# A change to a kernel

A Trainium2 kernel in raw Bass. Each change is traced through the code before it is run; then its result is given, and at the end why.

## The inputs

From the reference program:

~~~python
D_MODEL = 1024
BATCH = 1
SEQ = 1024
DEPTH = 2
GRID_W = 64
CTX_LEN = 256
D_MIX = 1024
HEAD_DIM = 64
EPS = 1e-6
A_GROUPS = 4
A_WIDTH = A_GROUPS * HEAD_DIM
CHUNK = 128
B_HEADS = 8
B_KV_HEADS = 2
B_GROUP = B_HEADS // B_KV_HEADS
B_WIDTH = B_HEADS * HEAD_DIM
B_KV_WIDTH = B_KV_HEADS * HEAD_DIM
Q_BLOCK = 128
ATTN_SCALE = HEAD_DIM ** -0.5
ROPE_THETA = 10000.0
HALF_ROT = HEAD_DIM // 2
ROPE_FREQS = HALF_ROT // 2
C_HEADS = 4
C_WIDTH = C_HEADS * HEAD_DIM
M_CHUNK = 128
F_BIAS_LO = 3.0
F_BIAS_HI = 6.0
SPLIT_SIZES = (A_WIDTH, A_WIDTH, A_WIDTH,
               B_WIDTH, B_KV_WIDTH, B_KV_WIDTH, B_WIDTH,
               C_WIDTH, C_WIDTH, C_WIDTH, C_WIDTH, C_WIDTH, 4 * C_HEADS)
D_IN = 3 * A_WIDTH + 2 * B_WIDTH + 2 * B_KV_WIDTH + 5 * C_WIDTH + 4 * C_HEADS
DEPTH_2 = 1
GLA_HEADS = 4
GLA_DK = 128
GLA_DV = 256
GLA_RANK = 16
GLA_TAU = 16.0
GLA_CHUNK = 64
GLA_QK = GLA_HEADS * GLA_DK
GLA_V = GLA_HEADS * GLA_DV
RET_HEADS = 4
RET_DK = 128
RET_DV = 256
def setup_inputs(seed=0):
    out = dict(first_inputs(seed))
    for name, value in second_inputs(seed + 1).items():
        if name != "x":
            out[name + "_2"] = value
    return out
def setup_inputs(seed=0):
    import zlib
    import numpy as np
    out = dict(_drawn_inputs(seed))
    spreads = {}
    factors = {'b_s': 8.0,
     'g_q': 8.0,
     'g_k': 8.0,
     'g_head': 5.52,
     'b_router_group_2': 3.547,
     'b_router_expert_2': 3.763}
    for name, (base, spread) in spreads.items():
        noise = np.random.default_rng([zlib.crc32(name.encode()), seed]).standard_normal(out[name].shape)
        drawn = base * np.exp(spread * noise) if base else spread * noise
        out[name] = __import__('jax').numpy.asarray(drawn.astype(out[name].dtype))
    for name, factor in factors.items():
        out[name] = (out[name] * factor).astype(out[name].dtype)
    return out
~~~

## The kernel

This version passes the check below. Parts that the changes do not touch are left out, as marked.

~~~python
from contextlib import ExitStack
import numpy as np
import concourse.bass as bass
from concourse import mybir
F32 = mybir.dt.float32
I32 = mybir.dt.int32
U32 = mybir.dt.uint32
ALU = mybir.AluOpType
ACT = mybir.ActivationFunctionType
AX = mybir.AxisListType.X
NC_T = 2
NL_T = 8
# ... lines 13 to 22 left out
class Signal:
    def __init__(self, sem, step):
        self.sem, self.step, self.n, self.at, self.counted = sem, step, 0, {}, False
    def by(self, *key):
        self.n += self.step
        assert self.at.setdefault(key, self.n) == self.n, key
        return self.sem, self.step
    def of(self, *key):
        return self.sem, (self.at[key] if self.counted else self.at.get(key, 1))
# ... lines 32 to 38 left out
    def seq(self, e, ins):
        self.n += 1
        ins.then_inc(self.sem, 1)
        e.wait_ge(self.sem, self.n)
# ... lines 43 to 51 left out
def bc(ap, n):
    return ap.unsqueeze(len(ap.shape)).broadcast_to(list(ap.shape) + [n])
# ... lines 54 to 56 left out
def mm(e, out, pairs):
    n = len(pairs)
    for i, (l, r) in enumerate(pairs):
        ins = e.matmul(out, l, r, start=(i == 0), stop=(i == n - 1))
# ... lines 61 to 63 left out
        ins = e.transpose(o, i, idn)
    return ins
def tile(t):
    return slice(t * 128, (t + 1) * 128)
# ... lines 68 to 71 left out
        self.arena, self.at = arena, 0
# ... lines 73 to 84 left out
def lockstep(units):
    units = list(units)
    while units:
        units = [u for u in units if next(u, units) is not units]
def rounds(units):
    units = list(units)
    while units:
        units = [u for u in units if next(u, units) is not units]
# ... lines 93 to 102 left out
class Blocks:
    def __init__(self, key, banks, cols, sets, rows, sums, first, dst, temps):
        self.key, self.banks, self.cols, self.sets, self.temps = key, banks, cols, sets, temps
        self.rows, self.sums, self.first, self.dst = rows, sums, first, dst
    def order(self):
# ... lines 108 to 114 left out
def staggered(units):
    before = None
    for u in units:
        for x in (u, before, u, before):
            if x is not None:
                next(x, None)
        before = u
    next(before, None)
    next(before, None)
def program(nc, I, out):
    with ExitStack() as ctx:
        arena = ctx.enter_context(nc.sbuf_tensor("arena", [128, ARENA], F32))
        psum = ctx.enter_context(nc.psum_tensor("psum", [128, 8, 512], F32))
# ... lines 128 to 134 left out
        def signal(name, step=1):
            s = Signal(ctx.enter_context(nc.semaphore(name)), step)
            every.append(s)
            return s
        def own(name):
            s = Own(ctx.enter_context(nc.semaphore(name)))
            every.append(s)
# ... lines 142 to 144 left out
        P = [psum[:, i, :] for i in range(8)]
# ... lines 146 to 151 left out
        vo, ao, go = own("vector_step"), own("scalar_step"), own("gpsimd_step")
# ... lines 153 to 162 left out
        ident, ones, sel4, bsel, small = al(128), al(128), al(4, 128), al(128), al(64)
        eps = small[:, 40:41]
        wslot_at = al.at
        wslot = [al(4096) for _ in range(3)]
        w_in_ = [landed(f"weights_landed{i}") for i in range(3)]
        MODs, MOD2 = [al(24, 2), al(24, 2)], al(48, 2)
        cvec, ctmp = al(2, 8, 2), al(8, 2)
        badd = [al(24), al(24), al(48)]
# ... lines 171 to 177 stand in the diff
            wseq += [("spare",)] if l == 0 else []
            wseq += [("ada",) + a for a in ada_later(l)]
            wseq += [("in", l, 4), ("in", l, 6), ("out", l, 0), ("out", l, 1)]
        wseq += [("gla", 0), ("gla", 1), ("gg", 0), ("gla", 2), ("gla", 3), ("gg", 2)]
        wseq += [("bg", 0), ("bgm", 0), ("bg", 1), ("ret", 0), ("bgm", 1), ("rg", 0)]
        wseq += [(n, h) for h in range(1, 4) for n in ("ret", "rg")]
# ... lines 184 to 186 left out
        wat = {name: n % 3 for n, name in enumerate(wseq)}
# ... lines 188 to 190 left out
        def weight(name, cols):
            return wslot[wat[name]][:, 0:8 * cols].rearrange("p (k n) -> p k n", k=8)
        def load_w(e, name, src, cols, freed=None):
            if freed is not None:
                e.wait_ge(*freed)
            e.dma_start(weight(name, cols), src).then_inc(*w_in_[wat[name]].by(name))
        def w_ready(name):
            return w_in_[wat[name]].of(name)
        proj, turned, prod = signal("pe_projected"), signal("pe_turned"), signal("pe_multiplied")
        acop, aexp, arst = signal("a_copied"), signal("a_exponentials"), signal("a_rstd")
        vsta, vcop, vmul = signal("v_statistics"), signal("v_copied"), signal("v_products")
        gmul = signal("g_products")
# ... lines 203 to 226 left out
        def pe_block(e, f, n, i):
            pair, wk, w, T = f.sets[n]
            x0, x1 = f.rows(pair)
            S, c = f.sums(pair), f.cols
# ... lines 231 to 236 left out
            if i == 1:
                e.wait_ge(*w_ready(wk))
# ... lines 239 to 267 left out
        def pe_blocks(e, f):
            for n, i in f.order():
                pe_block(e, f, n, i)
                yield
        def a_block_first(e, f, n):
# ... lines 273 to 275 left out
            e.activation(f.temps[0], P[f.banks[0]][:, 0:f.cols], ACT.Copy).then_inc(*bcop.by(f.key, n, 1))
        def a_block_corner(e, f, n):
            e.wait_ge(*part.of(f.key, n, 2))
            e.activation(f.dst(e, n, 11), P[f.banks[0]][:, 0:f.cols], ACT.Copy).then_inc(*bcop.by(f.key, n, 11))
        def v_blocks(e, f, ns):
            c = f.cols
# ... lines 282 to 304 left out
        def v_weight_sums(e, wk, w, T, plain, freed=None):
            c = w.shape[2] // 2
            lo, hi, L, R = slice(0, 4), slice(4, 8), slice(0, c), slice(c, 2 * c)
            e.wait_ge(*w_ready(wk))
# ... lines 309 to 328 left out
        def g_row_units(e, f, pair, freed):
            x0, x1 = f.rows(pair)
            S, lo, hi = f.sums(pair), slice(0, 4), slice(4, 8)
            def free(i):
                if freed is not None:
# ... lines 334 to 347 left out
        def sp_setup(e):
            for n, (dst, src) in enumerate(((cvec[:, 0], I["c"]), (cvec[:, 1], I["c2"]), (ident, I["k_ident"]),
                                            (gns[:, 0, :], I["g_norm"][0]), (gns[:, 1, :], I["g_norm"][1]),
                                            (gns[:, 2, :], I["norm_mix"]), (nf, I["norm_ffn"]), (badd[0], I["b_ada"][0]),
                                            (badd[1], I["b_ada"][1]), (badd[2], I["b_ada2"]))):
                e.dma_start(dst, src).then_inc(*(cv_in if n < 2 else const_in).by(n))
                if n == 1:
                    load_w(e, ("ada", 0, 0), I["w_ada"][0][0], 512)
            load_w(e, ("ada", 0, 1), I["w_ada"][0][1], 512)
            load_w(e, ("ada", 0, 2), I["w_ada"][0][2], 512)
        def const_ready():
            return const_in.sem, 16 * 8
        def v_setup(e):
            e.memset(eps, 1e-6).then_inc(*vmul.by("eps"))
            e.memset(ones, 1.0).then_inc(*vmul.by("ones"))
# ... lines 363 to 365 left out
            for i in range(2):
# ... lines 367 to 369 left out
                e.tensor_tensor(cvec[:, i], cvec[:, i], ctmp, ALU.mult).then_inc(*vmul.by("silu", i))
        def a_setup(e):
            e.wait_ge(*cv_in.of(1))
            e.wait_ge(*vmul.of("eps"))
            for i in range(2):
                if i:
                    e.wait_ge(*vmul.of("silu", 0))
                e.activation(ctmp, cvec[:, i], ACT.Exp, scale=-1.0).then_inc(*aexp.by("silu", i))
# ... lines 378 to 386 left out
        def g_pad(e, n, pad):
            go.seq(e, e.memset(pad, 0.0))
            e.wait_ge(*vmul.of("silu", 0 if n < 2 else 1))
            e.tensor_copy(pad.rearrange("p a (b x) -> p a b x", b=4)[:, :, :, 0:2],
                          cvec[:, 0 if n < 2 else 1].rearrange("p (a b) v -> p a b v", a=2)).then_inc(*gmul.by("pad", n))
        def pad_of(pad, k):
            return pad[:, k // 4, 32 * (k % 4):32 * (k % 4) + 32]
        def pe_ada(e, n, g, pad, bank):
            w = weight(("ada", n, g), 512)
            e.wait_ge(*w_ready(("ada", n, g)))
            e.wait_ge(*gmul.of("pad", 1 if (n, g) in ((0, 4), (0, 5)) else n))
            for s in range(2):
                for j in range(4):
# ... lines 400 to 405 stand in the diff
                e.wait_ge(*turned.of("ada", *ada_before(n, g)))
            e.tensor_copy(mrow, bank.rearrange("p (j c) -> p j c", j=4)).then_inc(*vcop.by("ada", n, g))
        def a_ada_row(e, n, g, mrow, bank):
            e.wait_ge(*proj.of("ada", n, g))
            if ada_before(n, g):
                e.wait_ge(*turned.of("ada", *ada_before(n, g)))
            e.activation(mrow, bank.rearrange("p (j c) -> p j c", j=4), ACT.Copy).then_inc(*acop.by("ada", n, g))
        def pe_ada_turn(e, n, g, mrow, bank, copied):
            e.wait_ge(*copied.of("ada", n, g))
            turn(e, [(bank[:, tile(j)], mrow[:, j, :]) for j in range(4)], ident).then_inc(*turned.by("ada", n, g))
        def v_ada_mod(e, n, g, bank):
            dst = (MODs[0], MODs[1], MOD2)[n]
            e.wait_ge(*turned.of("ada", n, g))
            d_ = dst[:, 4 * g:4 * g + 4, :]
            vo.seq(e, e.tensor_reduce(d_, bank.rearrange("p (a j x) -> p a x j", a=4, j=4)[:, :, 0:2, :], AX, ALU.add))
            e.tensor_tensor(d_, d_, bc(badd[n][:, 4 * g:4 * g + 4], 2), ALU.add).then_inc(*vmul.by("ada", n, g))
        al.at = top
# ... lines 423 to 427 left out
        al.at = keep + 18212
        n_ss = al(NT)
        bc1, bu2, bu3 = al(256), al(256), al(256)
        al.at = keep + 9252
        bT, bS = [al(3, 4, 256)], al(4, 4, 128)
        bT.append(al(3, 4, 256))
        assert al.at <= keep + 18212
        def rows(l, t):
# ... lines 436 to 438 left out
        def sp_rows_in(e):
            for t in range(NT):
                if t == 3:
                    load_w(e, ("ada", 0, 3), I["w_ada"][0][3], 512, proj.of("ada", 0, 0))
                    load_w(e, ("in", 0, 1), I["w_in"][1][0], 512, proj.of("ada", 0, 1))
                if t == 5:
                    load_w(e, ("in", 0, 0), I["w_in"][0][0], 512, proj.of("ada", 0, 2))
                e.dma_start(Y[:, t, :], rows(0, t)).then_inc(*rows_in[t].by("in", 0))
        def pe_ada0(e):
            e.wait_ge(*const_ready())
            e.wait_ge(*vmul.of("ones"))
# ... lines 450 to 465 left out
        def v_am(e, l):
            M = mod_of(l)
            e.wait_ge(*vmul.of("ada", l, (3, 5, 11)[l]))
            vo.seq(e, e.tensor_scalar(AM, M[:, 8:16, :], 1.0, None, ALU.add))
            e.tensor_tensor(AM, AM, bc(gns[:, l, :], 2), ALU.mult).then_inc(*vmul.by("am", l))
        def mod_of(l):
            return (MODs[0], MODs[1], MOD2)[l]
# ... lines 473 to 514 left out
        al.at = keep
# ... lines 516 to 523 left out
        def sp_gm(e, l):
# ... lines 525 to 528 left out
            load_w(e, ("in", l, 2), I["w_in"][2][l], 512, proj.of("ada", 0, 3) if l == 0 else proj.of("out", 0, NT - 1, 1))
        def pe_gm_tile(e, l, t):
            w0, w1 = weight(("in", l, 0), 512), weight(("in", l, 1), 512)
            full = t in tiles_of(l)
            c0 = 0 if full else 256
            if t == 0:
                e.wait_ge(*w_ready(("in", l, 1)))
# ... lines 536 to 544 left out
            if full:
                if t == tiles_of(l)[0]:
                    e.wait_ge(*w_ready(("in", l, 0)))
# ... lines 548 to 556 left out
        def gm_blocks(l):
            def rows(p):
# ... lines 559 to 579 left out
            sets = [(p, ("in", l, g), weight(("in", l, g), 512), parts(bT[g])) for p in range(1, NT // 2) for g in range(2)]
            return Blocks(("gm", l), (0, 1, 2, 3), 256, sets, rows, sums, first, dst, (bc1, bu2, bu3))
# ... lines 582 to 697 left out
        def v_gm_tile(e, l, t):
# ... lines 699 to 736 left out
            m = vo.did(e.tensor_tensor(v4, v4, bc(st[:, 0:4], 64), ALU.subtract))
# ... lines 738 to 745 left out
            e.tensor_tensor(v4, v4, bc(st[:, 4:8], 64), ALU.mult).then_inc(*vmul.by("gmn", l, t))
# ... lines 747 to 758 left out
            e.tensor_tensor(q4, P[4 + t % 2][:, 0:256].rearrange("p (g d) -> p g d", g=4), bc(bsT, 64), ALU.add
# ... lines 760 to 764 left out
        def v_gm(e, l):
            f = gm_blocks(l)
            if l == 0:
# ... lines 768 to 771 left out
                e.wait_ge(*turned.of("ada", 0, 3))
            gates, units = [v_weight_sums(e, ("in", l, g), weight(("in", l, g), 512), parts(bT[g]),
# ... lines 774 to 821 left out
        al.at = keep
# ... lines 823 to 839 left out
        def qk_last(l, kind):
            return max(n for n, k in enumerate(qk_sets(l)) if k[0] == kind)
# ... lines 842 to 848 left out
        def k_before(l, t, step):
            order = [u for p in k_order(l) for u in (2 * p, 2 * p + 1)]
            i = order.index(t) - step
            return order[i] if i >= 0 else None
        def k_slot(l, t):
            return 2 * (k_order(l).index(t // 2) % 2) + t % 2
        def z_before(l, t):
            order = [qk_pair(l, n) for n, k in enumerate(qk_sets(l)) if k[0] == "z"]
            i = order.index(t // 2)
            return 2 * order[i - 1] + t % 2 if i else None
# ... lines 859 to 880 left out
        def qk_blocks(l):
            sets, m = qk_sets(l), len(qk_pairs(l))
            pair = {gen: qk_pairs(l)[j] for kind, j, gen in sets}
            def rows(gen):
# ... lines 885 to 899 left out
            def dst(e, n, q):
# ... lines 901 to 906 left out
                if kind == "z":
                    if z_before(l, t) is not None and t // 2 != late_z(l):
# ... lines 909 to 913 left out
            return Blocks(("qk", l), (0, 1, 6, 7), 256,
                          [(gen, ("in", l, GROUP[kind]), weight(("in", l, GROUP[kind]), 512), qk_T(l, kind)) for kind, j, gen in sets],
                          rows, sums, first, dst, (bc1, bu2, bu3))
        def v_qk_weights(e, l, kind):
            if kind == "z":
                e.wait_ge(*gm_freed(l, 1))
            return v_weight_sums(e, ("in", l, GROUP[kind]), weight(("in", l, GROUP[kind]), 512), qk_T(l, kind), None,
# ... lines 921 to 948 left out
        def pe_qk_turns(e, l, n):
            for p in turns_in(l, n)[0]:
                for t in (2 * p, 2 * p + 1):
                    e.wait_ge(*vcop.of("kdup", l, t))
                    if k_before(l, t, 2) is not None:
# ... lines 954 to 987 left out
        def a_gate(e, l, kind, t):
            x, y = gate_of(l, kind, t)
            gate_whole(e, l, kind, t)
            order = [(k, u) for k, j, gen in qk_sets(l) if k != "q" for u in (2 * qk_pairs(l)[j], 2 * qk_pairs(l)[j] + 1)]
            older = [g for g in order[:order.index((kind, t))] if g[1] % 2 == t % 2]
# ... lines 993 to 1027 left out
        def g_qk(e, l, first):
            f = qk_blocks(l)
            N = len(f.sets)
            def square(t, kind):
# ... lines 1032 to 1043 left out
                elif k_before(l, t, 2) is not None:
                    e.wait_ge(*vmul.of("qk", l, k_before(l, t, 2), "k"))
                e.tensor_tensor(qk_squares(l, t, kind), x_, x_, ALU.mult).then_inc(*gmul.by("sq", l, t, kind))
            def rotate(t, kind):
# ... lines 1048 to 1056 left out
                if older is not None:
# ... lines 1058 to 1062 left out
            for n in range(1, N + 1):
# ... lines 1064 to 1066 left out
                if gen is not None and n > 1:
# ... lines 1068 to 1104 left out
        def v_qk(e, l, sums):
# ... lines 1106 to 1117 left out
            def scaled(ts, kind):
                for t in ts:
                    x3, y3, st, n = xyz(t, kind)
                    e.wait_ge(*arst.of("qk", l, t, kind))
                    e.tensor_tensor(x3, x3, bc(st, 64), ALU.mult).then_inc(*vsta.by("qks", l, t, kind))
# ... lines 1123 to 1141 left out
            def doubled(ts):
                for t in ts:
# ... lines 1144 to 1146 left out
                    if k_before(l, t, 4) is not None:
# ... lines 1148 to 1198 left out
                    v_gate_out(e, l, kind, t)
                for _ in new:
                    pass
        al.at = mark
        Pm, PT, sts = al(2, 2 * T), al(7, 512), al(6, 8)
        mrow1, Of, pad1 = KV[:, 0:4, 0:128], KV[:, 4:8, 0:128], KV[:, 8:10, 0:128]
        att2 = sel4[:, 0, :].rearrange("p (r d) -> p r d", r=2)
        S5 = psum[:, 0:5, :].rearrange("p b n -> p (b n)")
        def att_units(l):
            return [(t, h) for t in tiles_of(l) for h in range(0, 8, 2)]
# ... lines 1209 to 1218 stand in the diff
            freed = [done[0]] + ([done[1], late] if l == 0 else [late, done[1]])
            later = ada_later(l)
            for i, a in enumerate(later):
                load_w(e, ("ada",) + a, ada_src(*a), 512, freed[i] if i < 3 else proj.of("ada", *later[i - 3]))
            load_w(e, ("in", l, 4), I["w_in"][4][l], 512, proj.of("ada", *later[-3]))
            load_w(e, ("in", l, 6), I["w_in"][6][l], 272, proj.of("ada", *later[-2]))
            load_w(e, ("out", l, 0), I["w_out"][l][0], 512, proj.of("ada", *later[-1]))
# ... lines 1226 to 1237 left out
        def pe_att(e, l):
# ... lines 1239 to 1249 left out
            def values(u, gs):
                t, h = units[u]
                ng = att_tiles(l, u) // 2
                for g in gs:
                    if g >= ng:
                        continue
                    e.wait_ge(*copied_P(l, u, g))
                    if g == 0 and ada_free:
                        e.wait_ge(*ada_free.pop())
                    elif g == 0 and u:
                        e.wait_ge(*acop.of("values", l, u - 1))
                    for j in range(2):
                        ins = e.matmul(P[7][64 * j:64 * j + 64, 0:256],
                                       KV[:, 2 * g + j, 128 + 64 * (h // 4):192 + 64 * (h // 4)],
# ... lines 1264 to 1270 stand in the diff
                turn(e, [(P[6][:, tile(r)], Of[:, 2 * (u % 2) + r, :]) for r in range(2)], ident).then_inc(*turned.by("values", l, u))
                bank_free[1] = vmul.of("att", l, u)
            for u in range(len(units) + 3):
                if u < len(units):
                    t, h = units[u]
# ... lines 1276 to 1286 left out
                            e.wait_ge(*prod.of("scores", l, u, 0, T))
                        ins = e.matmul(att_scores(l, u, r)[:, a_:b_], qT[64 * r:64 * r + 64, h // 2, tile(t)],
                                       kT[64 * r:64 * r + 64, h // 4, a_:b_], start=True, stop=True)
                        if (r, b_) in ((0, T), (0, n - 256), (1, 256), (1, T)) or n < T:
                            ins.then_inc(*prod.by("scores", l, u, r, b_))
                if u == 0:
                    for who in ("v", "a", "g"):
                        e.wait_ge(*met[who].of(("qk", l)))
                v, w = u - 1, u - 2
                ng = att_tiles(l, v) // 2 if 0 <= v < len(units) else 0
                if ng:
                    e.wait_ge(*aexp.of("att", l, v, 0))
                for gs, ws in (((0, 1), (0, 1, 2)), ((2, 3), (3, 4))):
                    for g in gs:
                        if g < ng:
                            turn_P(v, g)
                    if 0 <= w < len(units):
                        values(w, ws)
                if ng > 4:
# ... lines 1306 to 1320 stand in the diff
                if u < len(units):
                    st = sts[:, u % 6, :]
                    if att_tiles(l, u) == NT:
                        e.wait_ge(*prod.of("scores", l, u, 1, T))
                        vo.seq(e, e.tensor_reduce(st[:, 3:4], S5[:, 1536:2560], AX, ALU.max))
                        e.wait_ge(*prod.of("scores", l, u, 0, 1024))
# ... lines 1327 to 1346 left out
                if x >= 0:
# ... lines 1348 to 1351 left out
                    e.wait_ge(*turned.of("values", l, x))
# ... lines 1353 to 1357 left out
                    for r in range(2):
                        yv = Y[:, t, 256 + 64 * (h + r):320 + 64 * (h + r)]
                        ins = e.scalar_tensor_tensor(yv, att2[:, r, :], st[:, 6 + r:7 + r], yv, ALU.mult, ALU.mult)
                    last = vo.did(ins)
                if u in (2, 3):
                    v_gate_log(e, l, "s", late_gates(l)[u - 2])
# ... lines 1364 to 1370 stand in the diff
            units = att_units(l)
            for u in range(len(units) + 2):
                v, w = u - 1, u - 2
                if 0 <= v < len(units):
                    for g in range(min(2, att_tiles(l, v) // 2)):
                        e.wait_ge(*turned.of("P", l, v, g))
                        e.activation(PT_of(l, v, g), P[5 + g % 2], ACT.Copy).then_inc(*acop.by("PT", l, v, g))
                if u < len(units):
                    n, st = att_tiles(l, u) * 128, sts[:, u % 6, :]
                    if u > 1:
                        e.wait_ge(*turned.of("P", l, u - 2, att_tiles(l, u - 2) // 2 - 1))
                    for r in (1, 0):
# ... lines 1383 to 1385 left out
                if w >= 0:
                    e.wait_ge(*prod.of("values", l, w))
                    if w > 1:
                        e.wait_ge(*turned.of("values", l, w - 2))
                    e.activation(Of[:, 2 * (w % 2):2 * (w % 2) + 2, :], P[7][:, 0:256].rearrange("p (r q) -> p r q", r=2), ACT.Copy
                                 ).then_inc(*acop.by("values", l, w))
# ... lines 1392 to 1399 left out
                mul = ada_steps(l, u)[0]
                if mul is not None:
                    a_ada_row(e, *ada_later(l)[mul], mrow1, P[7])
        al.at = keep
# ... lines 1404 to 1414 left out
        al.at = chunk_end
# ... lines 1416 to 1421 left out
        al.at = top
# ... lines 1423 to 1445 left out
        def sp_ml(e, l):
# ... lines 1447 to 1468 left out
            e.wait_ge(*turned.of("cols", l))
# ... lines 1470 to 1484 left out
        def pe_ml(e, l):
            w4, w6 = weight(("in", l, 4), 512), weight(("in", l, 6), 272)
            e.wait_ge(*w_ready(("in", l, 6)))
# ... lines 1488 to 1494 left out
            e.wait_ge(*w_ready(("in", l, 4)))
            for p, t in enumerate(ML4):
# ... lines 1497 to 1505 left out
                for q in INC_AT.get(p, ()):
# ... lines 1507 to 1527 left out
        def a_ml(e, l):
# ... lines 1529 to 1544 left out
            for p, t in enumerate(ML4):
# ... lines 1546 to 1582 left out
        def v_gate_rows(e, l):
# ... lines 1584 to 1589 left out
            for d in range(2):
# ... lines 1591 to 1593 left out
                for c in range(NT):
                    ins = e.tensor_tensor_scan(view(B_, 128 * c, 128 * c + 128), ones[r, 0:128],
# ... lines 1596 to 1605 left out
        def v_gate_ends(e, l):
            e.wait_ge(*gmul.of("stack", l))
            for d in range(2):
                r = rows4(d)
                to, frm, m3 = by_chunk(stack[r, :]), by_chunk(NM[r, :]), by_chunk(M[r, :])
                if d == 0:
                    e.tensor_copy(to[:, 0, :], frm[:, 0, :])
                    e.tensor_tensor(to[:, 1:NT, :], frm[:, 1:NT, :], bc(m3[:, 0:NT - 1, 127], 128), ALU.add)
                else:
# ... lines 1615 to 1617 left out
                    e.tensor_tensor(to[:, NC_T:NT - 1, :], frm[:, NC_T:NT - 1, :], bc(m3[:, NC_T + 1:NT, 0], 128), ALU.add)
                ins = e.tensor_tensor(by_chunk(stack[64 + 32 * d:68 + 32 * d, :]), by_chunk(Wd[r, :]),
                                      bc(frm[:, :, 0 if d else 127], 128), ALU.add)
            ins.then_inc(*vsta.by("stack", l))
            e.wait_ge(*vsta.of("stack", l))
            for d in range(2):
                r = rows4(d)
                ends = by_chunk(stack[r, :])[:, :, 0 if d else 127]
                ins = e.tensor_tensor(dx[r], bc(ends, 4), mid(ident[r, 32 * d:32 * d + 4], NT), ALU.mult)
# ... lines 1627 to 1631 left out
        def pe_gate_cols(e, l):
# ... lines 1633 to 1637 left out
            turn(e, [(cols_bank(c), stack[:, tile(c)]) for c in range(NT)], ident).then_inc(*turned.by("cols", l))
# ... lines 1639 to 1646 left out
        def a_gate_cols(e, l):
            m3 = P[6][:, 0:36 * NT].rearrange("p (c x) -> p c x", c=NT)
            w3 = P[7][:, 0:36 * NT].rearrange("p (c x) -> p c x", c=NT)
            e.wait_ge(*turned.of("cols", l))
# ... lines 1651 to 1659 left out
            ins.then_inc(*aexp.by("cols", l))
        def g_ones(e, l, t):
            e.wait_ge(*proj.of("ml4", l, t))
            e.memset(xs[:, 0:4, 128 * t + 64:128 * t + 65], 1.0).then_inc(*gmul.by("ones", l, t))
        def g_kw(e, l, q):
            d, n = INCS[q]
            c = scan_order(d)[n]
            e.wait_ge(*aexp.of("cols", l))
# ... lines 1668 to 1670 left out
            e.tensor_tensor(kw[:, q % 4, :].rearrange("p (a h n) -> p a h n", a=2, h=2),
                            kc(c).rearrange("p a (h n) -> p a h n", h=2),
                            bc(colA[:, c, 2 + d, :].rearrange("p (a h) -> p a h", a=2), 64), ALU.mult
                            ).then_inc(*gmul.by("kw", l, q))
        def pe_inc(e, l, q):
# ... lines 1676 to 1680 left out
            e.wait_ge(*gmul.of("ones", l, c))
# ... lines 1682 to 1691 left out
        def v_inc(e, l, q):
            d, n = INCS[q]
            c, b = scan_order(d)[n], inc_bank(q)
            e.wait_ge(*aexp.of("cols", l))
# ... lines 1696 to 1702 left out
        def g_ml(e, l):
            e.memset(gcol, 0.0).then_inc(*gmul.by("gcol", l))
            e.memset(stack, 0.0).then_inc(*gmul.by("stack", l))
            for p, t in enumerate(ML4):
                for q in INC_AT.get(p, ()):
# ... lines 1708 to 1748 left out
        def pe_heads(e, l, n):
            c = tiles_of(l)[n]
            e.wait_ge(*acop.of("mlv", l, c))
            e.wait_ge(*gmul.of("ones", l, ML4[-1]))
# ... lines 1753 to 1757 left out
        def v_scores(e, l, n):
# ... lines 1759 to 1762 left out
            for d in range(2):
                s = psum[:, 6:8, 260:390] if d else psum[:, 2:4, 256:386]
                ins = e.tensor_tensor(nd[:, d, :].rearrange("p (j r n) -> p r j n", j=2, r=2),
                                      s.rearrange("p r (j n) -> p r j n", j=2),
                                      bc(colA[:, c, d, :].rearrange("p (j r) -> p r j", r=2), 65), ALU.mult)
# ... lines 1768 to 1773 left out
        def v_heads(e, l, n):
# ... lines 1775 to 1784 left out
            vo.seq(e, e.tensor_tensor(n8[:, :, 0:64], n8[:, :, 0:64], bc(s_, 64), ALU.mult))
# ... lines 1786 to 1796 left out
        def g_heads(e, l, n):
# ... lines 1798 to 1804 left out
            go.seq(e, e.tensor_tensor(H3, H3, bc(scst[:, n % 2, 8:12], 64), ALU.mult))
            go.seq(e, e.tensor_tensor(h_, h_, gh, ALU.mult))
# ... lines 1807 to 1809 left out
        def sp_residual(e, l, n):
# ... lines 1811 to 1817 left out
            e.dma_start(xr[:, n % 2, :], rows(l, t)).then_inc(*rows_in[2 + n % 2].by("res", l, t))
# ... lines 1819 to 1840 left out
        def pe_gate_rows(e, l, n):
            e.wait_ge(*(acop.of("gate_row", l, n - 1, 1) if n else aexp.of("cols", l)))
            for q in range(2):
                e.wait_ge(*vsta.of("gate_row", l, n, q))
                e.matmul(P[2 + q], ones, dg[:, q].rearrange("p a b -> p (a b)"), start=True, stop=True
                         ).then_inc(*prod.by("gate_row", l, n, q))
        def v_gate_diag(e, l, n):
            if n == 0:
                e.wait_ge(*vsta.of("ends", l))
                e.wait_ge(*turned.of("cols", l))
                e.wait_ge(*nm_out.of(l, 1))
            for q in range(2):
                if n:
                    e.wait_ge(*prod.of("gate_row", l, n - 1, q))
                cols = MODs[l][:, 16 + 4 * q:20 + 4 * q, gates_of(l)[n]]
                e.tensor_tensor(dg[:, q], mid(ident, 4), bc(cols, 128), ALU.mult).then_inc(*vsta.by("gate_row", l, n, q))
# ... lines 1857 to 1860 left out
        def v_row(e, key, cols, n):
            for j in range(n):
                if j >= 2:
                    e.wait_ge(*prod.of(*key, j - 2))
                e.tensor_scalar(dgs[key[0]][:, j % 2, :], ident, cols[:, j:j + 1], None, ALU.mult
                                ).then_inc(*vsta.by(*key, j))
        def pe_row(e, key, n, banks):
            for j in range(n):
# ... lines 1869 to 1871 left out
                e.matmul(banks[j % len(banks)][:, 0:128], ones, dgs[key[0]][:, j % 2, :], start=True, stop=True
# ... lines 1873 to 1877 left out
        def pe_out(e, l):
            w = [weight(("out", l, g), 512) for g in range(2)]
# ... lines 1880 to 1882 left out
            def product(n, g, ks):
                if ks[0] == 0:
                    if n == 0:
                        e.wait_ge(*w_ready(("out", l, g)))
# ... lines 1887 to 1913 left out
            def norm_turn(n):
                for u in us[n]:
# ... lines 1916 to 1924 left out
                    before.append(u)
# ... lines 1926 to 1986 left out
        def a_out(e, l):
# ... lines 1988 to 1994 left out
            def stats(key, t, src, s_):
                if summed:
                    e.wait_ge(*arst.of(*summed[-1]))
                summed.append((key + "s", l, t))
# ... lines 1999 to 2115 left out
        al.at = top
# ... lines 2117 to 2122 left out
        def v_af(e):
            vo.seq(e, e.tensor_scalar(AF, MOD2[:, 32:40, 0], 1.0, None, ALU.add))
            vo.seq(e, e.tensor_tensor(AF, AF, nf, ALU.mult))
        al.at = work
        BF, BB, VT, KT, QT = [0, 0], [0, 0], [0, 0], [0, 0], [0, 0]
# ... lines 2128 to 2159 left out
        def due(g, slots, after=0):
            return [(h, i) for h in range(4) for i, s in enumerate(slots) if SLOTS * h + s + after == g]
        def due_next(g, slots, after=0):
# ... lines 2163 to 2277 left out
        def a_gla_end(e, h, i):
            b_, order = BB[h % 2], back_order()
# ... lines 2280 to 2294 left out
        def pe_gla_tile(e, h, f, q):
            (kind, i), w, b = GLA_UNITS[f], weight(("gla", h), 512), tile_bank(f)
            if q == 0:
                if f == 0:
                    e.wait_ge(*w_ready(("gla", h)))
# ... lines 2300 to 2316 left out
        def pe_gla_bgm(e, t, q):
            w = weight(("bgm", 0), 512)
            if q == 0:
                if t < 2:
                    e.wait_ge(*w_ready(("bgm", 0)))
# ... lines 2322 to 2508 left out
        def pe_gla_gg(e, h, i):
            c, part, wg = NC_T + i // 2, i % 2, weight(("gg", h), 256)
            if i == 0:
                e.wait_ge(*w_ready(("gg", h)))
# ... lines 2513 to 2708 left out
        al.at = ret_work
        sgg = al(2, 512)
        zg6 = al(512)
        al.at = ret_work + 3584
        mTg, mSg = al(3, 4, 256), al(4, 4, 128)
        gslot = raw_z + [zg6, arena[:, ret_work + 11320:ret_work + 11832]]
        al.at = ret_work
# ... lines 2716 to 2729 left out
        def merge_blocks(name):
            every_set = merge_sets(name)
            T, S = (mTg, mSg) if name == "bg" else (mTr, mSr)
            def rows(n):
# ... lines 2734 to 2767 left out
        def merge_m(e, name, g, t):
            wm = weight((name + "m", g), 512)
            if t == 0:
                e.wait_ge(*w_ready((name + "m", g)))
# ... lines 2772 to 2941 left out
        al.at = ret_work
# ... lines 2943 to 2970 left out
        def pe_ret_in(e, h):
            w, order = weight(("ret", h), 512), back_order()
            e.wait_ge(*w_ready(("ret", h)))
# ... lines 2974 to 2999 left out
        def a_ret_in(e, h):
            order = back_order()
# ... lines 3002 to 3024 left out
        def v_ret_in(e, h):
            order = back_order()
            vo.seq(e, e.memset(Sfr[:, 0, :], 0.0))
            for p in range(NT + 1):
                i = p % 2
                if p < NT:
                    e.wait_ge(*acop.of("ret", h, p))
                    e.tensor_copy(Vr[:, order[p], :], P[i][:, 256:512]).then_inc(*vcop.by("ret", h, p))
# ... lines 3033 to 3047 left out
        def g_ret_in(e, h):
            order = back_order()
# ... lines 3050 to 3082 left out
        def v_ret_back(e, h, n):
            order = back_order()
# ... lines 3085 to 3108 left out
        def pe_ret_gate(e, h, c):
            wg = weight(("rg", h), 256)
            if c == NC_T:
                e.wait_ge(*w_ready(("rg", h)))
# ... lines 3113 to 3232 left out
        al.at = ret_work
        al.at = ret_work + 1024
# ... lines 3235 to 3253 left out
        def pe_out2(e):
            w = [weight(("out2", g), 512) for g in range(2)]
            for t in range(NL_T + 1):
                if t < NL_T:
                    for g in range(2):
# ... lines 3259 to 3262 left out
                        else:
                            e.wait_ge(*w_ready(("out2", g)))
# ... lines 3265 to 3306 left out
        def a_out2(e):
            for t in range(NL_T + 1):
# ... lines 3309 to 3312 left out
                if t:
                    u = t - 1
                    e.wait_ge(*turned.of("hn", u, 0))
                    for j in range(4):
                        ins = e.activation(OT[:, j, tile(u)], P[4][:, tile(j)], ACT.Identity,
                                           bias=MOD2[:, 24 + j, 0:1], scale=AF[:, j:j + 1])
# ... lines 3319 to 3339 left out
        def v_out2(e):
            e.tensor_tensor(foldl, ident[:, 0:36], ident[:, 64:100], ALU.add).then_inc(*vsta.by("foldl"))
            e.wait_ge(*acop.of("gate_row2"))
            for t in range(NL_T + 1):
# ... lines 3344 to 3356 left out
                if t:
                    u = t - 1
                    e.wait_ge(*turned.of("hn", u, 1))
                    for j in range(4):
                        ins = e.tensor_scalar(OT[:, 4 + j, tile(u)], P[5][:, tile(j)],
                                              AF[:, 4 + j:5 + j], MOD2[:, 28 + j, 0:1], ALU.mult, ALU.add)
# ... lines 3363 to 3375 left out
        def v_choose(e, a, b):
# ... lines 3377 to 3379 left out
            def pick_first(oh, val, vmax, m, r_, t_):
                step(e.tensor_tensor(oh, val, bc(vmax, m), ALU.is_equal))
                step(e.tensor_tensor(oh, oh, mid(r_, n), ALU.mult))
                step(e.tensor_reduce(t_, oh, AX, ALU.max))
                step(e.tensor_tensor(oh, oh, bc(t_, m), ALU.is_equal))
# ... lines 3385 to 3390 left out
            e.tensor_tensor(x_, gl, bc(s_[:, 0], 4), ALU.subtract).then_inc(*vsta.by("gx", a))
            step(e.tensor_scalar(g_, g_, -1.0, 1e30, ALU.add, ALU.mult))
            step(e.tensor_copy(m2, el))
            step(e.tensor_tensor(m1.rearrange("p t (g x) -> p (t g) x", g=4), m2.rearrange("p t (g x) -> p (t g) x", g=4),
                                 bc(g_.rearrange("p t g -> p (t g)"), 8), ALU.add))
# ... lines 3396 to 3409 left out
        al.at = ret_work
# ... lines 3411 to 3414 left out
        al.at = ret_work + 4104
# ... lines 3416 to 3421 left out
        al.at = late + 512
        em, em2, OH, MS, lgT, foldl = al(8, 32), al(8, 32), al(2, 8, 32), al(8, 32), al(128), al(36)
        assert al.at <= ret_work + 8192
        al.at = ret_work
# ... lines 3426 to 3443 left out
        def pe_route(e):
# ... lines 3445 to 3448 left out
            e.matmul(b[:, 0:256], ones, PS[:, 0:8, :].rearrange("p t x -> p (t x)"), start=False, stop=True)
            ins = e.matmul(b[:, 256:288], ones, PS[:, 8, :], start=True, stop=True)
            ins.then_inc(*prod.by("ranks"))
            e.wait_ge(*vsta.of("gate_row3"))
            for j in range(8):
                ins = e.matmul(P[6 + j // 4][:, tile(j % 4)], ones, dg3[:, j, :], start=True, stop=True)
# ... lines 3455 to 3484 left out
        def g_route(e):
# ... lines 3486 to 3493 left out
            go.seq(e, e.tensor_tensor(dl, dl, rb, ALU.subtract))
# ... lines 3495 to 3502 left out
            e.wait_ge(*vsta.of("rows"))
# ... lines 3504 to 3514 left out
        def v_route(e):
# ... lines 3516 to 3521 left out
            for j in range(8):
                ins = e.tensor_scalar(dg3[:, j, :], ident, MOD2[:, 40 + j, 0:1], None, ALU.mult)
# ... lines 3524 to 3538 left out
            step(e.tensor_tensor(cb, bc(r_, 15), mid(thr[:, 0:15], 16), ALU.is_ge))
# ... lines 3540 to 3543 left out
            step(e.tensor_tensor(cx, bc(C, 14), mid(thr[:, 1:15], 32), ALU.is_gt))
# ... lines 3545 to 3556 left out
            step(e.tensor_tensor(tmp, mid(FX, 16), bc(q_, 32), ALU.is_le))
# ... lines 3558 to 3562 left out
            step(e.tensor_tensor(BL, mid(iota[:, 0:32], 16), bc(s_, 32), ALU.is_equal))
            e.tensor_tensor(BL, BL, bc(tk.rearrange("p j t -> p (j t)"), 32), ALU.mult).then_inc(*vmul.by("slots"))
            step(e.tensor_scalar(rq, Fi, nX, None, ALU.mult))
            step(e.tensor_scalar(FX, Xi, nF, None, ALU.mult))
            step(e.tensor_tensor(cmp, mid(FX, 32), bc(rq, 32), ALU.is_lt))
# ... lines 3568 to 3573 left out
            e.tensor_copy(ints[:, 0:64].rearrange("p (a b) -> p a b", a=2), gs[:, 0:2, :]).then_inc(*vsta.by("rows"))
            step(e.tensor_scalar(FX, iota[:, 0:32], nF, None, ALU.mult))
            step(e.tensor_tensor(cmp, mid(FX, 32), bc(rq, 32), ALU.is_lt))
# ... lines 3577 to 3644 left out
        def pe_up(e, n):
            gu, x_, b = weight(("gu", n), 512), xb[n % 2], P[2 + n % 2]
# ... lines 3647 to 3649 left out
            e.wait_ge(*w_ready(("gu", n)))
# ... lines 3651 to 3693 left out
        def a_turn(e, n):
# ... lines 3695 to 3697 left out
            for j in range(4):
                ins = e.activation(xb[n % 2][:, j, :], P[0][:, tile(j)], ACT.Identity, bias=MOD2[:, 24 + j, 0:1],
# ... lines 3700 to 3719 left out
        def v_turn(e, n):
# ... lines 3721 to 3723 left out
            for j in range(4, 8):
                ins = e.tensor_scalar(xb[n % 2][:, j, :], P[1][:, tile(j - 4)], AF[:, j:j + 1], MOD2[:, 24 + j, 0:1],
# ... lines 3726 to 3861 left out
            a_final(e)
        def gpsimd(e):
            g_pad(e, 0, pad0)
            for l in range(DEPTH):
                new = g_gm(e, l)
                meet(e, "g", ("gm", l))
# ... lines 3868 to 3873 stand in the diff
                meet(e, "g", ("layer", l))
            g_gla(e)
            meet(e, "g", ("gla",))
            g_merge(e, "bg")
            meet(e, "g", ("merged", "bg"))
            g_ret(e)
# ... lines 3880 to 3949 left out
def _constants():
# ... lines 3951 to 3964 left out
    rst = np.ones((128, T), np.float32)
# ... lines 3966 to 3968 left out
    row, col = (tok // 64).astype(np.float32), (tok % 64).astype(np.float32)
    f = (np.float32(10000.0) ** (-np.arange(16, dtype=np.float32) / np.float32(16))).astype(np.float32)
    tab = np.zeros((1024, 128), np.float32)
    for n, p in enumerate((row, col)):
# ... lines 3973 to 3981 left out
    for n, p in enumerate((row, col)):
# ... lines 3983 to 4000 left out
    for n, L in enumerate(LEVELS):
# ... lines 4002 to 4008 left out
def _groups(w, cols):
    return [np.ascontiguousarray(w[:, c].reshape(8, 128, len(c)).transpose(1, 0, 2)) for c in cols]
def _cols(v):
    return np.ascontiguousarray(v.reshape(-1, 128).T)
def _inputs(x):
    r = dict(_constants())
# ... lines 4015 to 4023 left out
    cols = [[av, au], [az, bk, bv], [bq], [bz], [ck, cv], [co, cz], [cq, cgp]]
    cols = [np.concatenate(c) for c in cols]
    sp = [np.arange(i * 512, (i + 1) * 512) for i in range(12)]
    for l in range(2):
        lists["w_ada"].append(_groups(x["w_ada"][l], sp[:6]))
        lists["b_ada"].append(_cols(x["b_ada"][l]))
        lists["g_norm"].append(_cols(x["g_norm"][l]))
        lists["w_s"].append(x["w_s"][l].transpose(2, 0, 1))
        lists["b_s"].append(x["b_s"][l].T)
        lists["g_q"].append(x["g_q"][l])
        lists["g_k"].append(x["g_k"][l])
        lists["b_gates"].append(x["b_gates"][l].reshape(4, 4)[[0, 2, 1, 3]].T)
        lists["g_head"].append(x["g_head"][l])
        lists["w_out"].append(_groups(x["w_out"][l], sp[:2]))
        for g, a in enumerate(_groups(x["w_in"][l], cols)):
            w_in[g].append(a)
# ... lines 4040 to 4042 left out
def _flat(r):
    out = {}
    for k, v in r.items():
        if isinstance(v, list):
            out.update(_flat({f"{k}_{i}": a for i, a in enumerate(v)}))
# ... lines 4048 to 4050 left out
def _named(r, nc, prefix=""):
    out = {}
    for k, v in (r.items() if isinstance(r, dict) else enumerate(r)):
        name = f"{prefix}{k}"
        if isinstance(v, (dict, list)):
# ... lines 4056 to 4059 left out
    return out if isinstance(r, dict) else [out[i] for i in range(len(r))]
# ... lines 4061 to 4069 left out
~~~

## The check

Each version is built for the chip and then run in the instruction-level simulator with its race detector on. The run must end, and the outputs must be finite and agree with the reference within bounds. A version can fail by a data race, a semaphore race, a deadlock, NaN or inf, wrong values, a read of memory that it has not written, or a refusal by the build. The simulator fills memory that was never written with NaN and refuses most reads of bytes that still belong to an earlier tile.

## Change 1, to the kernel above

~~~diff
--- before.py
+++ after.py
@@ -171,7 +171,11 @@
         gns, nf = al(3, 8), al(8)
         top = al.at
         def ada_later(l):
-            return [(0, 4), (0, 5)] + [(1, g) for g in range(6)] if l == 0 else [(2, g) for g in range(12)]
+            if l == 0:
+                return [(0, 4), (0, 5)] + [(1, g) for g in range(6)]
+            return [(2, g) for g in (4, 0, 5, 1, 6, 2, 7, 3, 8, 9, 10, 11)]
+        def latent_only(n, g):
+            return n and g >= 4
         wseq = [("ada", 0, g) for g in range(4)]
         for l in range(DEPTH):
             wseq += [("in", l, g) for g in ((1, 0, 2) if l == 0 else (0, 1, 2))]
@@ -400,6 +404,23 @@
                     ins = e.matmul(bank[32 * j:32 * j + 32, :], pad_of(pad, 2 * j + s), w[:, 2 * j + s, :],
                                    start=(s == 0), stop=(s == 1))
             ins.then_inc(*proj.by("ada", n, g))
+        def g_ada_sums(e, n, g):
+            w = weight(("ada", n, g), 512)
+            e.wait_ge(*w_ready(("ada", n, g)))
+            go.seq(e, e.tensor_tensor(w, w, bc(cvec[:, 0 if n < 2 else 1, :, 0], 512), ALU.mult))
+            go.seq(e, e.tensor_tensor(w[:, 0:4], w[:, 0:4], w[:, 4:8], ALU.add))
+            go.seq(e, e.tensor_tensor(w[:, 0:2], w[:, 0:2], w[:, 2:4], ALU.add))
+            e.tensor_tensor(w[:, 0], w[:, 0], w[:, 1], ALU.add).then_inc(*gmul.by("ada", n, g))
+        def pe_ada_columns(e, n, g, bank):
+            w = weight(("ada", n, g), 512)
+            e.wait_ge(*gmul.of("ada", n, g))
+            for j in range(4):
+                ins = e.matmul(bank[:, j:j + 1], w[:, 0, tile(j)], ones[:, 0:1], start=True, stop=True)
+            ins.then_inc(*proj.by("ada", n, g))
+        def v_ada_columns(e, n, g, bank):
+            e.wait_ge(*proj.of("ada", n, g))
+            e.tensor_tensor((MODs[0], MODs[1], MOD2)[n][:, 4 * g:4 * g + 4, 0], bank[:, 0:4], badd[n][:, 4 * g:4 * g + 4], ALU.add
+                            ).then_inc(*vmul.by("ada", n, g))
         def v_ada_row(e, n, g, mrow, bank):
             e.wait_ge(*proj.of("ada", n, g))
             if ada_before(n, g):
@@ -1209,10 +1230,16 @@
         def att_tiles(l, u):
             return NC_T if att_units(l)[u][0] < NC_T else NT
         def ada_steps(l, u):
-            ng, step, at = (8, 4, 2) if l == 0 else (12, 2, 4)
-            mul = (u - at) // step if u >= at and (u - at) % step == 0 and (u - at) // step < ng else None
-            tr = (u - at - 1) // step if u > at and (u - at - 1) % step == 0 and (u - at - 1) // step < ng else None
-            return mul, tr
+            order = ada_later(l)
+            rows = [i for i, a in enumerate(order) if not latent_only(*a)]
+            cols = [i for i, a in enumerate(order) if latent_only(*a)]
+            at = dict(zip([2, 6, 10, 14, 18, 22] if l == 0 else [4, 7, 10, 13], rows))
+            col_at = dict(zip([26, 30] if l == 0 else [6, 9, 12, 16, 19, 22, 25, 28], cols))
+            return at.get(u), at.get(u - 1), col_at.get(u)
+        def g_att(e, l):
+            for a in ada_later(l):
+                if latent_only(*a):
+                    g_ada_sums(e, *a)
         def sp_att(e, l):
             done = [part.of(("qk", l), qk_last(l, kind), 3) for kind in "zs"]
             late = vmul.of("gate", l, late_gates(l)[1], "s")
@@ -1264,7 +1291,7 @@
                                        PT_of(l, u, g)[:, 256 * j:256 * j + 256], start=(g == 0), stop=(g == ng - 1))
                     if g == ng - 1:
                         ins.then_inc(*prod.by("values", l, u))
-            ada_free = []
+            ada_free, row_read, col_read = [], [], []
             def turn_values(u):
                 e.wait_ge(*acop.of("values", l, u))
                 take(1)
@@ -1306,15 +1333,25 @@
                     turn_P(v, 4)
                 if w >= 1:
                     turn_values(w - 1)
-                mul, tr = ada_steps(l, u)
+                mul, tr, col = ada_steps(l, u)
+                if col is not None:
+                    if col_read:
+                        e.wait_ge(*col_read.pop())
+                    if row_read:
+                        e.wait_ge(*row_read.pop())
+                    pe_ada_columns(e, *ada_later(l)[col], P[7][:, 256:512])
+                    col_read.append(vmul.of("ada", *ada_later(l)[col]))
                 if mul is not None:
                     e.wait_ge(*acop.of("values", l, w))
+                    if col_read:
+                        e.wait_ge(*col_read.pop())
                     pe_ada(e, *ada_later(l)[mul], pad1, P[7])
                     ada_free.append(acop.of("ada", *ada_later(l)[mul]))
                 if tr is not None:
                     e.wait_ge(*acop.of("values", l, w))
                     pe_ada_turn(e, *ada_later(l)[tr], mrow1, P[7], acop)
                     ada_free.append(vmul.of("ada", *ada_later(l)[tr]))
+                    row_read[:] = [vmul.of("ada", *ada_later(l)[tr])]
         def v_att(e, l):
             units, last = att_units(l), None
             for u in range(len(units) + 3):
@@ -1364,7 +1401,9 @@
                 elif u == 4:
                     for t in late_gates(l):
                         v_gate_out(e, l, "s", t)
-                mul, tr = ada_steps(l, u)
+                mul, tr, col = ada_steps(l, u)
+                if col is not None:
+                    v_ada_columns(e, *ada_later(l)[col], P[7][:, 256:512])
                 if tr is not None:
                     v_ada_mod(e, *ada_later(l)[tr], P[7])
         def a_att(e, l):
@@ -3868,6 +3907,7 @@
                 g_qk(e, l, new)
                 meet(e, "g", ("qk", l))
                 g_pad(e, l + 1, pad1)
+                g_att(e, l)
                 meet(e, "g", ("att", l))
                 g_ml(e, l)
                 g_out(e, l)
~~~

### Trace

1. The hunks, in order.
 - `ada_later(1)` becomes g = 4,0,5,1,6,2,7,3,8..11. This permutes `wseq` and slot assignments. `latent_only` is true for n ≥ 1 with g ≥ 4.
 - `g_ada_sums` scales and folds a weight slot in place on GpSimd (`go`, `gmul`). `pe_ada_columns` makes four one-column matmuls (`proj`). `v_ada_columns` adds the bias into column 0 of MOD (`vmul`).
 - `ada_steps` returns mul, tr and col. `g_att` runs all sums of a layer.
 - `pe_att` gains `row_read`, `col_read` and a column step in `P[7][:, 256:512]`.
 - `v_att` gains the column read of the same region.
 - The `gpsimd` stream calls `g_att` after `g_pad`.

2. Schedule by hand. For l=0, rows are indices 0..5, that is (0,4),(0,5),(1,0)..(1,3), at u=2,6,10,14,18,22. Columns (1,4),(1,5) come at u=26,30. For l=1, rows (2,0),(2,1),(2,2),(2,3) are indices 1,3,5,7 at u=4,7,10,13. Columns (2,4),(2,5),(2,6),(2,7),(2,8)..(2,11) are indices 0,2,4,6,8..11 at u=6,9,12,16,19,22,25,28. The last is below the 32 units of eight latent tiles times four. Every group is produced once.

3. Could the new order deadlock the weight ring? `load_w` index i ≥ 3 waits for `proj` of index i-3. Index 3, (2,1), waits for (2,4) at u=6 and is used at u=7. Index 5, (2,2), waits for (2,5) at u=9 and is used at u=10. Index 7 waits for (2,6) at u=12 and is used at u=13. Index 4 waits for (2,0) at u=4. GpSimd processes indices 0,2,4,6,8.., and each load with i ≥ 3 itself waits only for the `proj` of an earlier PE step. The last three frees name `later[-3]`..`later[-1]`, all columns with a `proj.by`. No cycle appears in this ring.

4. Can a slot be overwritten during the GpSimd fold? The next load waits for `proj`, whose matmul waited `gmul.of("ada", n, g)`, after the final fold. The intermediate folds use `go.seq`, which waits on completion. The first fold waits `w_ready`. This chain is complete.

5. Is the fold arithmetic right? `w` is [128,8,512]; `bc(cvec[..., :, 0], 512)` is [128,8,512]. The folds go 8→4→2→1, and `w[:, 0, tile(j)].T @ ones[:, 0:1]` gives 128 outputs in one column, matching `bank[:, j:j + 1]`. `badd[n][:, 4g:4g+4]` and MOD column 0 are both [128,4]. `g_pad(e, l + 1, pad1)` has already waited for silu 0 (l=0) or silu 1 (l=1), so `cvec` is final. All GpSimd operands are SBUF; the DVE add has one PSUM input. Legal.

6. Is column 1 of the skipped groups read? `v_am` reads `M[:, 8:16, :]`, groups 2 and 3, still rows. The printed `MOD2[:, 24 + j, 0:1]`, `MOD2[:, 32:40, 0]` and `MOD2[:, 40 + j, 0:1]` use column 0. `gates_of(1)` is left out. `v_am`'s waits for (1,5) and (2,11) remain the last updates of their tables, since the row turns finish at u=23 and u=14.

7. `ada_before` is in left-out lines. Whether it names a group that is no longer turned cannot be decided here.

8. Does a column matmul's `start=True` damage the values accumulation? In step u, `values(w, (0,1,2))` and `values(w, (3,4))` close the group for w=u-2 before the column block, and the next values group begins with `start=(g == 0)`. The cleared bits are harmless.

9. Next, who else is in bank 7 when the columns are written? ScalarE evacuates values by `e.wait_ge(*prod.of("values", l, w))` and then `e.activation(Of[...], P[7][:, 0:256]..., ACT.Copy)`, signalling `acop("values", l, w)`. The row branch has `e.wait_ge(*acop.of("values", l, w))` before `pe_ada`. The column branch has only `col_read.pop()`, `row_read.pop()` and the `gmul` wait inside `pe_ada_columns`.

10. First trip, l=0, u=26, w=24. PE ends `values(24)`, increments `prod`, and ScalarE may start reading `P[7][:, 0:256]`. PE then runs `turn_values(23)`, whose wait is `acop.of("values", 0, 23)`, one unit too early. `col_read` is empty; `row_read` holds `vmul("ada",0-layer list,(1,3))` from u=23, long past. `gmul("ada",1,4)` depends on a weight load and GpSimd only. `take(1)` concerns bank 6, and its recorded `bank_free[1]` is a `vmul` for an earlier unit's att. PE then writes `P[7][:, 256:260]` on all 128 partitions. No printed wait orders it after ScalarE's copy of values 24.

11. Do disjoint columns close this? The byte ranges 0:256 and 256:260 do not overlap, but both lie in one 2 KiB bank and in all four quadrants. The Trainium skill's PSUM page states that a TensorE write and a ScalarE read of one bank and quadrant at once raise a collision even at disjoint columns, and that guarding must be by bank and quadrant. Disjointness does not close it.

12. The reverse side, DVE. `v_ada_columns` waits for `proj` and reads `P[7][:, 0:4]` of the upper half. In u=27, PE calls `values(25)`. `ada_free` received nothing from the column, so the branch waits only `acop.of("values", 0, 24)`. The `vmul` in `col_read` is not taken until the next col or row step, u=30. The DVE read is therefore unordered with PE's write of `P[7][64 * j:64 * j + 64, 0:256]`, and with ScalarE's read for values 24. In l=1 the pattern repeats from u=6.

13. Does the kernel elsewhere keep bank order? `v_ret_in` waits `acop.of("ret", h, p)` before reading `P[i][:, 256:512]`, and `v_att` starts its early maximum at `S5[:, 1536:2560]`, a bank edge, while the other row's scores are written. Those lines are consistent with bank-level ordering.

14. Row and column overlap: `pe_ada` at u=7 writes all of P[7] after `col_read.pop()` for (2,4), and the column at u=9 waits for `row_read` of u=8's turn. Those pairs are ordered.

15. Weighing: the arithmetic, ring and slot lifetimes hold. Bank 7 gains a PE writer and a DVE reader not ordered with ScalarE's evacuation or the next values matmul; this arises first at l=0, u=26. The unseen `ada_before` is a lesser risk. The forecast is a PSUM bank conflict reported as a data race.

Verdict before the run: it fails with a data race (chance of passing: 12 in 100).

### Result

The version failed with a data race.

~~~text
PsumBankConflict: PSUM bank conflict (core 0): PE WRITE(psum) and the earlier Activation READ(psum) both use PSUM bank 7, partitions 0-31, and nothing orders them: the earlier instruction is Activation instruction #510 and engine PE is only synchronized with Activation instructions through #507.
Prior Instruction I-28327 : ACT Activation wait:S[pe_turned]>=166 out=[dt.float32@arena_set+35152:[[53200, 128], [256, 2], [1, 128]]] in=[dt.float32@psum_set+3584:[[4096, 128], [1, 256]], 0, 1, 0] func=ActivationFunctionType.Copy  update:S[a_copied]++1
Current Instruction I-2633 :  PE Matmult wait:S[g_products]>=46 out=[dt.float32@psum_set+3840:[[4096, 128], [1, 1]]] in=[dt.float32@arena_set+128:[[53200, 128], [1, 1]], dt.float32@arena_set+9152:[[53200, 128], [1, 128]]] start_tensor_calc=True stop_tensor_calc=True tile_size=(128, 128) tile_position=(0, 0) 
~~~

## Trying a fix

Steps 9 to 11 found this fault. The prior line is ScalarE's values copy from `psum_set+3584` (`P[7]`); the current line is the column matmul at 3840, 256 columns on. PE waits only `g_products` and knows Activation through #507, not #510. Step 12's later bank sharing needs an order too.

~~~diff
--- before.py
+++ after.py
@@ -1340,6 +1340,8 @@
                     if row_read:
                         e.wait_ge(*row_read.pop())
+                    e.wait_ge(*acop.of("values", l, w))
                     pe_ada_columns(e, *ada_later(l)[col], P[7][:, 256:512])
                     col_read.append(vmul.of("ada", *ada_later(l)[col]))
+                    ada_free.append(vmul.of("ada", *ada_later(l)[col]))
                 if mul is not None:
                     e.wait_ge(*acop.of("values", l, w))
~~~

The `acop` wait puts ScalarE's copy before the column write. The `ada_free` entry makes the next `values` group wait for DVE's column read, and ScalarE's next copy follows that group through `prod`. No column step shares `u` with a row or turn step, so the list holds one entry at each pop. Row turns already use this pattern, so a deadlock is unlikely. A hidden fault in left-out lines, such as a column 1 reader, remains the main risk. Chance of passing: 87 in 100.

The patched version passed the check.

The pass confirms that the two waits together suffice for the check; neither was run alone, nor the patch on a chip. The try's "PE waits only `g_products`" is false: at l=0, u=26, `row_read.pop()` also waits for a `vmul`, of no help here. The patch is a cure: both waits are real orders on bank 7. With it the `col_read` waits are redundant, as the `row_read` waits already were, because `ada_free` holds the same `vmul` and the next `values` call waits for it first.

## Why change 1 failed

The rule, from the message and the Trainium skill's PSUM page, is that two engines need an order per bank and quadrant, even over disjoint columns. Before the change, `acop.of("values", l, w)` stood before each row write and turn into `P[7]`, and `ada_free` held back the next values group. On a chip, such an overlap can end with an error status and wrong values.

The trace in hindsight. Step 10 decided it; step 11 closed the disjoint-column escape. Step 3 is false where it says of the last three frees "all columns": for l=0, `later[-3]` is (1,3), a row group. Its `proj` still comes from `pe_ada`, so the ring conclusion stands.

Step 12's second fault, DVE's read against the next values matmul, never reached a message, because the run stopped at the column write, so it rests on the printed lines alone. The patched version orders it through `ada_free`. Step 7 left `ada_before` open; the patched version keeps the same order of groups, and its pass settles that for the check. Step 10's remark on what `bank_free[1]` holds rests on left-out lines and is doubtful, since `a_att` shows that turned parts of unit 25 also pass through `P[6]` before `turn_values(23)`. The message shows that PE had still not waited for the values copy.

To carry over. When a new producer is placed in unused columns of a shared PSUM bank, check that it is ordered after every other engine's latest access to that bank and quadrant, and that the next access there by another engine, a read included, is ordered after the new write and the new read.
